# A change to a kernel

A Trainium2 kernel in Tile. Each change is traced through the code before it is run; then its result is given, and at the end why.

## The inputs

From the reference program:

~~~python
D_MODEL = 1024
BATCH = 1
SEQ = 1024
DEPTH = 1
DEC_BATCH = 8
DEC_SEQ = 1
PAST_LEN = 8192
PAGE_SIZE = 128
D_MIX = D_MODEL
N_MIXERS = 4
GROUP_W = D_MIX // N_MIXERS
HEADS_PER_MIXER = 4
HEAD_DIM = GROUP_W // HEADS_PER_MIXER
IN_WIDTH = 8 * GROUP_W
CONV_A_WIDTH = 31
CONV_D_WIDTH = 3
POOL_WINDOWS = (2, 4, 8, 16)
POOL_BUF = max(POOL_WINDOWS) - 1
CHUNK = 128
D_FF = -(-8 * D_MODEL // (3 * 256)) * 256
N_MOD = 6
RMS_EPS = 1e-6
LN_EPS = 1e-5
kernel_name = 'hymba_conv_pool_gmlp_shortconv_decoder'
_first_inputs = setup_inputs
_narrow_inputs = setup_inputs
~~~

The reference program's inputs, by name, type and shape:

~~~text
x_prompt: float32 [1, 1024, 1024]
x_sample: float32 [8, 1, 1024]
c_prompt: float32 [1, 1024]
c_sample: float32 [8, 1024]
state_conv_a: float32 [1, 8, 30, 256]
state_pool_b: float32 [1, 8, 15, 256]
state_conv_d: float32 [1, 8, 2, 256]
w_ada: float32 [1, 1024, 6144]
b_ada: float32 [1, 6144]
g_pre_mix: float32 [1, 1024]
g_post_mix: float32 [1, 1024]
w_in: float32 [1, 1024, 2048]
conv_a_w: float32 [1, 31, 256]
conv_a_b: float32 [1, 256]
ln_a_g: float32 [1, 256]
ln_a_b: float32 [1, 256]
pool_w: float32 [1, 4, 64, 64]
pool_scale: float32 [1, 256]
ln_c_g: float32 [1, 256]
ln_c_b: float32 [1, 256]
sgu_w: float32 [1, 4, 128, 128]
sgu_b: float32 [1, 4, 128]
conv_d_w: float32 [1, 3, 256]
w_out: float32 [1, 1024, 1024]
g_pre_ffn: float32 [1, 1024]
g_post_ffn: float32 [1, 1024]
w_gate: float32 [1, 1024, 2816]
w_up: float32 [1, 1024, 2816]
w_down: float32 [1, 2816, 1024]
~~~

## The kernel

This version passes the check below. Parts that the changes do not touch are left out, as marked.

~~~python
import numpy as np
import concourse.bacc as bacc
import concourse.bass as bass
import concourse.tile as tile
from concourse import mybir
from concourse.bass_utils import run_bass_kernel_spmd
F32 = mybir.dt.float32
F32R = mybir.dt.float32r
I32 = mybir.dt.int32
AF = mybir.ActivationFunctionType
ALU = mybir.AluOpType
P = 128
D = 1024
KD = 8
SEQ = 1024
ND = 8
T = SEQ + ND
GW = 256
DFF = 2816
W = 344
NC = 3
NT = DFF // P
KH = NT // 2
CW = (256, 256, 260, 260)
CO = (0, 256, 512, 772)
CP = (256, 256, 260, 252)
CM = 260
G0 = 512
ORDER_GU = ("P1", "P6", "P5", "P7", "P2", "P3", "P4")
ORDER_DN = ("P1", "P6", "P7", "P4", "P5", "P3", "P2")
NP = 3
RMS_EPS = 1e-6
LN_EPS = 1e-5
VB, VGPRE, VGPOST, VGFFN, VGPF = 0, 48, 56, 64, 72
VCAW, VCAB, VLAG, VLAB, VPS, VCDW, VINVW, VEPS, VW00, VB0 = 80, 142, 144, 146, 148, 150, 156, 158, 159, 161
NV = 163
IN_ORDER = [2, 0, 3, 1]
def build(nc, tc, a, o, dr):
    from contextlib import ExitStack
    ctx = ExitStack()
    with ctx:
        const = ctx.enter_context(tc.tile_pool(name="const", bufs=1))
        big = ctx.enter_context(tc.tile_pool(name="big", bufs=1))
        sm = ctx.enter_context(tc.tile_pool(name="sm", bufs=2))
        pp = ctx.enter_context(tc.tile_pool(name="pp", bufs=8, space=bass.MemoryType.PSUM))
        def psum():
            return pp.tile([P, 512], F32, tag="ps", name="ps")
        tagof, keep, rings = {}, [], {}
        def bt(shape, dt, tag, name):
            t = big.tile(shape, dt, tag=tag, name=name)
            tagof[id(t)] = tag
            keep.append(t)
            return t
        def ring(nm, n=3):
            i = rings.get(nm, 0)
            rings[nm] = (i + 1) % n
            return f"{nm}{i}"
        free = []
        wrs = ["wr0", "wr1", "wr2"]
        def slot(shape, name, dt=F32):
            return bt(shape, dt, free.pop(0), name)
        def drop(*tiles):
            for t in tiles:
                free.append(tagof.pop(id(t)))
        def load(shape, src, name, tag=None):
            t = const.tile(shape, F32, name=name, tag=tag or name)
            nc.sync.dma_start(out=t, in_=src)
            return t
        sides = []
        def step():
            for g in list(sides):
                if next(g, "end") == "end":
                    sides.remove(g)
        def drain(g):
            if g in sides:
                sides.remove(g)
            for _ in g:
                pass
        def put(dst, src, n=2):
            def g():
                for _ in range(n):
                    yield
                nc.sync.dma_start(out=dst, in_=src)
            sides.append(g())
        cs = sm.tile([P, KD, 32], F32, tag="tmp", name="cs", bufs=4)
        nc.sync.dma_start(out=cs, in_=a["c"])
        xk = [big.tile([P, T], F32, tag=f"y{k}", name=f"x{k}") for k in range(KD)]
        def x_load(part):
            for k in range(KD):
                if part == 0:
                    nc.sync.dma_start(out=xk[k][:, 0:2 * W], in_=a["xa"][k])
                else:
                    nc.sync.dma_start(out=xk[k][:, 2 * W:T], in_=a["xb"][k])
        x_load(0)
        vec = load([P, NV], a["vec"], "vec")
        ident = load([P, P], a["ident"], "ident")
        ones = const.tile([P, P], F32, name="ones")
        nc.vector.memset(ones, 1.0)
        def v(i, n=1):
            return vec[:, i:i + n]
        def fetch(src, kt, n):
            raw = bt([P, kt, n], F32, wrs.pop(0), "wr")
            nc.sync.dma_start(out=raw, in_=src)
            return raw
        def split(raw, kt, n, hi=None, lo=None, lo_eng=None):
            if hi is None:
                hi = bt([P, kt, n], F32R, ring("wh"), "wh")
                lo = bt([P, kt, n], F32R, ring("wl"), "wl")
            nc.scalar.copy(out=hi, in_=raw)
            (lo_eng or nc.gpsimd).tensor_tensor(out=lo, in0=raw, in1=hi.bitcast(F32), op=ALU.subtract)
            wrs.append(tagof.pop(id(raw)))
            return hi, lo
        stream = []
        inflight = []
        ready = []
        def add_weights(src, kt=KD, n=P, tags=None, lo_eng=None):
            stream.append((src, kt, n, tags, lo_eng))
        def w_fetch():
            if stream:
                e = stream.pop(0)
                inflight.append((fetch(*e[:3]), e))
        def w_split():
            if not inflight:
                w_fetch()
            raw, (src, kt, n, tags, lo_eng) = inflight.pop(0)
            hi = lo = None
            if tags is not None:
                hi = bt([P, kt, n], F32R, tags[0], "whx")
                lo = bt([P, kt, n], F32R, tags[1], "wlx")
            ready.append(split(raw, kt, n, hi, lo, lo_eng))
        def w_next():
            if inflight or stream:
                w_split()
            w_fetch()
        def w_take():
            if not ready:
                w_next()
            return ready.pop(0)
        def mm3(out, w, x, start, stop, more=False):
            (wh, wl), (xh, xl) = w, x
            nc.tensor.matmul(out, wh, xh, start=start, stop=False, skip_group_check=more)
            nc.tensor.matmul(out, wh, xl, start=False, stop=False, skip_group_check=more)
            nc.tensor.matmul(out, wl, xh, start=False, stop=stop, skip_group_check=more)
        def cols(c):
            return slice(W * c, W * c + W)
        def npc(c):
            return W if c < 2 else W - ND
        DS = slice(W - ND, W)
        sig = sm.tile([P, KD, 32], F32, tag="tmp", name="csig", bufs=4)
        nc.scalar.activation(out=sig, in_=cs, func=AF.Sigmoid)
        csil = const.tile([P, KD, 32], F32, tag="q3", name="csil")
        nc.vector.tensor_tensor(out=csil, in0=cs, in1=sig, op=ALU.mult)
        mod = const.tile([P, 12, 4, 9], F32, name="mod")
        gmul = {}
        for nm in ("g1", "gt1", "g2", "gt2"):
            gmul[nm] = const.tile([P, KD, 9], F32, name=nm)
        def ada_fetch(s, q, start=False):
            if start:
                t = big.tile([P, 2, 4, P], F32, tag=("y8", "y9", "y11", "y13")[q] if s % 2 else f"t{q}", name="adas")
            else:
                t = bt([P, 2, 4, P], F32, wrs.pop(0), "wr")
            nc.sync.dma_start(out=t, in_=a["wada"][s, q])
            return t
        def ada_mm(acc, q, piece):
            for kk in range(2):
                k = 2 * q + kk
                for g in range(4):
                    nc.tensor.matmul(acc[32 * g:32 * g + 32, :P], csil[:, k, :], piece[:, kk, g, :], start=(k == 0), stop=(k == KD - 1))
        def ada_evac(acc, eng):
            st = sm.tile([P, P], F32, tag="ada", name="ada", bufs=1)
            (eng.copy if eng is nc.scalar else eng.tensor_copy)(out=st, in_=acc[:, :P])
            return st
        def ada_turn(st):
            tp = psum()
            nc.tensor.transpose(tp[:, :P], st, ident)
            return tp
        def ada_finish(s, st, tp=None):
            tp = tp or ada_turn(st)
            tv = tp[:, :P].rearrange("p (g r) -> p g r", g=4)[:, :, 0:9]
            nc.vector.tensor_tensor(out=mod[:, s], in0=tv, in1=v(VB + 4 * s, 4)[:, :, None].to_broadcast([P, 4, 9]), op=ALU.add)
            if s < 4:
                t0 = 2 * s
                nc.vector.scalar_tensor_tensor(out=gmul["g1"][:, t0:t0 + 2], in0=mod[:, s, 2:4], scalar=1.0,
                                               in1=v(VGPRE + t0, 2)[:, :, None].to_broadcast([P, 2, 9]), op0=ALU.add, op1=ALU.mult)
            else:
                t = s - 4
                nc.gpsimd.tensor_scalar(out=gmul["gt1"][:, t], in0=mod[:, s, 0], scalar1=v(VGPOST + t), scalar2=None, op0=ALU.mult)
                nc.gpsimd.tensor_scalar(out=gmul["g2"][:, t], in0=mod[:, s, 2], scalar1=1.0, scalar2=v(VGFFN + t),
                                        op0=ALU.add, op1=ALU.mult)
                nc.gpsimd.tensor_scalar(out=gmul["gt2"][:, t], in0=mod[:, s, 3], scalar1=v(VGPF + t), scalar2=None, op0=ALU.mult)
        def ada_rest():
            cur = ada_fetch(4, 0)
            st = None
            for s in range(4, 12):
                for q in range(4):
                    yield
                    if q == 0:
                        acc = psum()
                    ada_mm(acc, q, cur)
                    wrs.append(tagof.pop(id(cur)))
                    if (s, q) != (11, 3):
                        cur = ada_fetch(s + (q + 1) // 4, (q + 1) % 4)
                    if q == 0 and st is not None:
                        ada_finish(s - 1, st)
                st = ada_evac(acc, nc.scalar)
            yield
            ada_finish(11, st)
        def sh1(k):
            return mod[:, k // 2, k % 2]
        def sh2(k):
            return mod[:, 4 + k, 1]
        def newton(vv, y, t, p, out):
            nc.vector.tensor_scalar(out=t.bitcast(I32), in0=vv.bitcast(I32), scalar1=1, scalar2=None, op0=ALU.logical_shift_right)
            nc.vector.tensor_scalar(out=y.bitcast(I32), in0=t.bitcast(I32), scalar1=-1.0, scalar2=float(0x5F3759DF),
                                    op0=ALU.mult, op1=ALU.add)
            nc.vector.tensor_tensor(out=t, in0=y, in1=y, op=ALU.mult)
            nc.vector.tensor_tensor(out=t, in0=vv, in1=t, op=ALU.mult)
            nc.vector.tensor_scalar(out=p, in0=t, scalar1=0.375, scalar2=-1.25, op0=ALU.mult, op1=ALU.add)
            nc.vector.tensor_tensor(out=t, in0=p, in1=t, op=ALU.mult)
            nc.vector.scalar_tensor_tensor(out=y, in0=t, scalar=1.875, in1=y, op0=ALU.add, op1=ALU.mult)
            newton_step(vv, y, t, out)
        def newton_step(vv, y, t, out):
            nc.vector.tensor_tensor(out=t, in0=y, in1=y, op=ALU.mult)
            nc.vector.scalar_tensor_tensor(out=t, in0=vv, scalar=-0.5, in1=t, op0=ALU.mult, op1=ALU.mult)
            nc.vector.scalar_tensor_tensor(out=out, in0=t, scalar=1.5, in1=y, op0=ALU.add, op1=ALU.mult)
        def small_rsqrt(src, n, out, scale, eps):
            m = src.shape[0]
            vv = sm.tile([P, 9], F32, tag="nv", name="nv")[:m, :n]
            y = sm.tile([P, 9], F32, tag="ny", name="ny")[:m, :n]
            t = sm.tile([P, 9], F32, tag="nt", name="nt")[:m, :n]
            p = sm.tile([P, 9], F32, tag="np", name="np")[:m, :n]
            nc.vector.tensor_scalar(out=vv, in0=src, scalar1=scale, scalar2=eps, op0=ALU.mult, op1=ALU.add)
            newton(vv, y, t, p, out)
        def wide_r(S, tag, W=W, root=True):
            ps = psum()
            nc.tensor.matmul(ps[:, :W], ones, S, start=True, stop=True)
            y = sm.tile([P, W], F32, tag="nw1", name="nw1", bufs=1)
            t = sm.tile([P, W], F32, tag="nw2", name="nw2", bufs=1)
            r = vv = const.tile([P, W], F32, tag=tag, name="r")
# ... lines 240 to 244 left out
            else:
                p = sm.tile([P, W], F32, tag="tmp", name="nw3", bufs=4)[:, :W]
# ... lines 247 to 249 left out
        def compact_r(S, n, out):
            nb = -(-n // P)
            offs = [min(P * b, n - P) for b in range(nb)]
            m9 = sm.tile([P, 9], F32, tag="ns", name="ns")
            for b0 in range(0, nb, 4):
                ps = psum()
                bs = range(b0, min(b0 + 4, nb))
                for b in bs:
# ... lines 258 to 260 left out
            r9 = sm.tile([P, 9], F32, tag="nr", name="nr")
            small_rsqrt(m9[:, :nb], nb, r9[:, :nb], 1.0 / D, RMS_EPS)
            yield
            for b0 in range(0, nb, 4):
                ps = psum()
                w0 = 0
                for b in range(b0, min(b0 + 4, nb)):
                    dg = sm.tile([P, P], F32, tag="dg", name="dg")
# ... lines 269 to 275 left out
        def w0_fetch(q):
            w0[q] = fetch(a["w_first"][q], 2, 4 * P)
        def w0_split(q, lo_eng=None):
            hi = lo = None
            if q == 3:
                hi = big.tile([P, 2, 4 * P], F32R, tag="y14", name="w0h")
                lo = big.tile([P, 2, 4 * P], F32R, tag="y15", name="w0l")
            w0[q] = split(w0[q], 2, 4 * P, hi, lo, lo_eng=lo_eng)
        def first_w(j):
            return lambda k: tuple(t[:, k % 2, P * j:P * j + P] for t in w0[k // 2])
        for j, n in enumerate(IN_ORDER):
            w_in[n] = first_w(j)
        def tile_w(w):
            return lambda k: (w[0][:, k], w[1][:, k])
        rx = big.tile([P, 2 * W], F32, tag="y12", name="rx")
        Sx = big.tile([P, 2 * W], F32, tag="y10", name="Sx")
        def x_stat(S, cl, sq_tile, eng):
            for k in range(KD):
                if k == 0:
                    nc.scalar.activation(out=S, in_=xk[k][:, cl], func=AF.Square)
                else:
                    sq = sq_tile(k)
                    nc.scalar.activation(out=sq, in_=xk[k][:, cl], func=AF.Square)
                    eng.tensor_tensor(out=S, in0=S, in1=sq, op=ALU.add)
        def rx_out(dst):
            return lambda ps, t0, n: nc.scalar.copy(out=dst[:, t0:t0 + n], in_=ps[:, :n])
        st_pieces = {}
        def next_slice(s):
            w0_fetch(s)
            for q in range(4):
                st_pieces[s, q] = ada_fetch(s, q, True)
        next_slice(0)
        x_stat(Sx, slice(0, 2 * W), lambda k: big.tile([P, 2 * W], F32, tag=f"y{13 if k % 2 else 11}", name="sqx"), nc.vector)
        comp = compact_r(Sx, 2 * W, rx_out(rx))
        next(comp)
        hh = [big.tile([P, T], F32R, tag=f"h{k}", name=f"hh{k}") for k in range(KD)]
        hl = [big.tile([P, T], F32R, tag=f"h{8 + k}", name=f"hl{k}") for k in range(KD)]
        yt = {}
        def modulate(src, G, S, r, hi, lo, k, c):
            for _ in modulate_steps(src, G, S, r, hi, lo, k, c):
                pass
        def modulate_steps(src, G, S, r, hi, lo, k, c):
            n0 = npc(c)
            tmp = sm.tile([P, W], F32, tag="tmp", name="tmp", bufs=4)
            nc.vector.scalar_tensor_tensor(out=tmp[:, :n0], in0=src[:, :n0], scalar=G[:, k, 0:1], in1=r[:, :n0],
                                           op0=ALU.mult, op1=ALU.mult)
            yield
            nc.scalar.activation(out=hi[:, :n0], in_=tmp[:, :n0], func=AF.Identity, bias=S(k)[:, 0:1])
            nc.vector.scalar_tensor_tensor(out=lo[:, :n0], in0=tmp[:, :n0], scalar=S(k)[:, 0:1], in1=hi[:, :n0].bitcast(F32),
                                           op0=ALU.add, op1=ALU.subtract)
            if c == 2:
                td = sm.tile([P, ND], F32, tag="td", name="td", bufs=2)
                nc.gpsimd.tensor_tensor(out=td, in0=src[:, DS], in1=G[:, k, 1:9], op=ALU.mult)
                nc.gpsimd.tensor_tensor(out=td, in0=td, in1=r[:, DS], op=ALU.mult)
                nc.gpsimd.tensor_tensor(out=td, in0=td, in1=S(k)[:, 1:9], op=ALU.add)
                nc.gpsimd.tensor_copy(out=hi[:, DS], in_=td)
                nc.gpsimd.tensor_tensor(out=lo[:, DS], in0=td, in1=hi[:, DS].bitcast(F32), op=ALU.subtract)
        for j in range(2):
            add_weights(a["w_v"][j], 4, GW, tags=(f"y{8 + 2 * j}", f"y{9 + 2 * j}"))
        for n in (6, 7, 4, 5, 12, 14, 13, 15, 10, 11):
            add_weights(a["w_in"][n])
        for n in range(KD):
            add_weights(a["w_out"][n], tags=(f"h{2 * n - 2}", f"h{2 * n - 1}") if n > 1 else None, lo_eng=nc.gpsimd if n % 2 else nc.vector)
        accs = [(IN_ORDER[j], 0) for j in range(4)] + [(IN_ORDER[j], 1) for j in range(3)]
        first = {}
        def hx(k, c):
            return hh[k][:, cols(c)], hl[k][:, cols(c)]
        def h_tiles(k2, c):
            gs = [h_tile(k, c) for k in k2]
            for g in gs:
                next(g)
            for g in gs:
                next(g, None)
        def h_tile(k, c):
            return modulate_steps(xk[k][:, cols(c)], gmul["g1"], sh1, rx[:, cols(c)] if c < 2 else rx2, hh[k][:, cols(c)], hl[k][:, cols(c)], k, c)
        def ks(s):
            return 2 * s, 2 * s + 1
        acc = psum()
        for q in range(4):
            ada_mm(acc, q, st_pieces.pop((0, q)))
        w0_split(0)
        st = ada_evac(acc, nc.scalar)
        next_slice(1)
        next(comp)
        next_slice(2)
        tp = ada_turn(st)
        next(comp, None)
        ada_finish(0, st, tp)
        for c in range(2):
            h_tiles(ks(0), c)
        for key in accs:
            first[key] = psum()
        for s in range(4):
            for j, (n, c) in enumerate(accs):
                for k in ks(s):
                    mm3(first[n, c][:, :W], w_in[n](k), hx(k, c), k == 0, k == KD - 1)
                if s == 2 and j == 5:
                    Sx2 = sm.tile([P, W], F32, tag="nw1", name="Sx2", bufs=1)
                    x_stat(Sx2, slice(2 * W, T), lambda k: sm.tile([P, W], F32, tag="tmp", name="sqx", bufs=4), nc.vector)
                    rx2 = const.tile([P, W], F32, tag="p3", name="rx2")
                    comp = compact_r(Sx2, W, rx_out(rx2))
                    w_split()
                    w_split()
                if s < 3:
                    if j == 0:
                        w0_split(s + 1)
                        acc = psum()
                    for q in ((0, 1, 2, 3), (0, 1, 2), (0, 1, 2))[s] if j == 1 else (3,) if j == 3 and s else ():
                        ada_mm(acc, q, st_pieces.pop((s + 1, q)))
                    if j == (3 if s else 1):
                        st = ada_evac(acc, nc.scalar)
                    if j == (4 if s else 2):
                        ada_finish(s + 1, st)
                        for cc in range(2):
                            h_tiles(ks(s + 1), cc)
                        if s == 0:
                            next_slice(3)
                            w_fetch()
                            x_load(1)
                        if s == 1:
                            w_fetch()
        sgut = load([P, 4, P], a["sgut"], "sgut", "p0")
        sgub = load([P, 2, P], a["sgub"], "sgub", "q0")
        lnc = load([P, 2, GW], a["lnc"], "lnc", "p2")
        lncg, lncb = lnc[:, 0], lnc[:, 1]
        poolw = load([P, 2, P], a["poolw"], "poolw", "q1")
        icnt = load([P, 2, 16], a["icnt"], "icnt")
        sta = load([P, 2, ND, 31], a["sta"], "sta", "p1")
        stb = load([P, 2, ND, 16], a["stb"], "stb", "q2")
        std = load([P, 2, ND, 3], a["std"], "std")
        nc.gpsimd.affine_select(out=sgut, in_=sgut, pattern=[[0, 4], [1, P]], compare_op=ALU.is_ge, fill=0.0, base=0,
                                channel_multiplier=-1)
        def ytiles(k, th, tl):
            yt[k] = (bt([P, 2, G0], F32R, th, f"ya{k}"), bt([P, 2, T - G0], F32R, tl, f"yb{k}"))
        def y_parts(k, t0, t1):
            for g, (b0, b1) in enumerate(((0, G0), (G0, T))):
                s0, s1 = max(t0, b0), min(t1, b1)
                if s0 < s1:
                    yield yt[k][g][:, 0, s0 - b0:s1 - b0], yt[k][g][:, 1, s0 - b0:s1 - b0], slice(s0 - t0, s1 - t0)
        def y_split(k, src, tk, lo_eng=None):
            for hi, lo, s in y_parts(k, tk.start, tk.stop):
                nc.scalar.copy(out=hi, in_=src[:, s])
                (lo_eng or nc.vector).tensor_tensor(out=lo, in0=src[:, s], in1=hi.bitcast(F32), op=ALU.subtract)
        za, ca = {}, {}
        state = {}
        sg = {}
        def a_start(i):
            za[i] = big.tile([P, 30 + SEQ], F32, tag=f"y{12 + i}", name=f"za{i}")
            nc.gpsimd.memset(za[i][:, 0:30], 0.0)
            sg[i] = big.tile([P, T], F32, tag=f"t{i}", name="sg")
        def gate(i):
            def fn(ps, c):
                nc.scalar.activation(out=sg[i][:, cols(c)], in_=ps[:, :W], func=AF.Sigmoid)
            return fn
        def value(i):
            def fn(ps, c):
                n0 = npc(c)
                nc.vector.tensor_tensor(out=za[i][:, 30 + W * c:30 + W * c + n0], in0=ps[:, :n0], in1=sg[i][:, W * c:W * c + n0], op=ALU.mult)
                if c == 2:
                    nc.vector.tensor_tensor(out=sta[:, i, :, 30], in0=ps[:, DS], in1=sg[i][:, SEQ:T], op=ALU.mult)
            return fn
        def conv_a(per):
            for i in range(2):
                acc = ca[i] = big.tile([P, T], F32, tag=f"y{14 + i}", name=f"ca{i}")
                nc.vector.tensor_scalar(out=acc[:, :SEQ], in0=za[i][:, 0:SEQ], scalar1=v(VCAW + 31 * i), scalar2=v(VCAB + i),
                                        op0=ALU.mult, op1=ALU.add)
                for j in range(1, 31):
                    nc.vector.scalar_tensor_tensor(out=acc[:, :SEQ], in0=za[i][:, j:j + SEQ], scalar=v(VCAW + 31 * i + j),
                                                   in1=acc[:, :SEQ], op0=ALU.mult, op1=ALU.add)
                    if (j - 1) % per[i] == per[i] - 1:
                        yield
                nc.sync.dma_start(out=o["nap"][:, i], in_=za[i][:, SEQ:SEQ + 30])
            nc.sync.dma_start(out=o["nas"], in_=sta[:, :, :, 1:31])
            for i in range(2):
                t = sm.tile([P, ND, 31], F32, tag="nrm", name="cad", bufs=4)
                nc.gpsimd.tensor_tensor(out=t, in0=sta[:, i], in1=v(VCAW + 31 * i, 31)[:, None, :].to_broadcast([P, ND, 31]), op=ALU.mult)
                nc.vector.tensor_reduce(out=ca[i][:, SEQ:T], in_=t, axis=mybir.AxisListType.X, op=ALU.add)
                nc.vector.tensor_scalar(out=ca[i][:, SEQ:T], in0=ca[i][:, SEQ:T], scalar1=v(VCAB + i), scalar2=None, op0=ALU.add)
            yield
            for i in range(2):
                ytiles(i, f"y{12 + i}", f"t{4 + i}")
            nrm = ln_a((0, 1, 2, 3))
            yield from pause(3)
            ln_a_back((0, 1, 2, 3), nrm)
            state["a0"] = True
            yield
            nrm = ln_a((4, 5, 6, 7))
            yield from pause(3)
            ln_a_back((4, 5, 6, 7), nrm)
            yield
            nrm = ln_a((8,))
            yield from pause(5)
            ln_a_back((8,), nrm)
        def pause(n):
            for _ in range(n):
                yield
        def ln_a(grp):
            ng = len(grp)
            m = P if grp[0] < 8 else ND
            mv = sm.tile([P, 4, 2], F32, tag="mv", name="mv")
            rs = sm.tile([P, 4], F32, tag="rs", name="rs")
            pss = []
            for j, b in enumerate(grp):
                if j % 2 == 0:
                    ps = psum()
                o0 = GW * (j % 2)
                pss.append(ps[:, o0:o0 + GW])
                for i in range(2):
                    nc.tensor.transpose(ps[:m, o0 + P * i:o0 + P * i + P], ca[i][:, P * b:P * b + m], ident)
            for j, b in enumerate(grp):
                st = sm.tile([P, 6], F32, tag="bst", name="bst")
                nc.vector.bn_stats(out=st[:m], in_=pss[j][:m])
                nc.vector.bn_aggr(out=mv[:m, j], in_=st[:m])
            small_rsqrt(mv[:m, :ng, 1], ng, rs[:m, :ng], 1.0, LN_EPS)
            nrm = []
            for j, b in enumerate(grp):
                nr = sm.tile([P, GW], F32, tag="nrm", name="nrm", bufs=4)
                nrm.append(nr)
                nc.vector.tensor_scalar(out=nr[:m], in0=pss[j][:m], scalar1=mv[:m, j, 0:1], scalar2=rs[:m, j:j + 1],
                                        op0=ALU.subtract, op1=ALU.mult)
            return nrm
        def ln_a_back(grp, nrm):
            m = P if grp[0] < 8 else ND
            t0 = P * grp[0]
            nn = m * len(grp)
            tk = slice(t0, t0 + nn)
            for i in range(2):
                ps = psum()
                for j, b in enumerate(grp):
                    nc.tensor.transpose(ps[:, P * j:P * j + m], nrm[j][:m, P * i:P * i + P], ident[:m, :m])
                nc.scalar.activation(out=ca[i][:, tk], in_=ps[:, :nn], func=AF.Silu, scale=v(VLAG + i), bias=v(VLAB + i))
                y_split(i, ca[i][:, tk], tk, nc.gpsimd if grp[0] == 8 or i else nc.vector)
        vn, cu = {}, {}
        vds = {}
        def c_start():
            for j in range(2):
                vn[j] = big.tile([P, 4, GW], F32, tag=f"t{2 + j}", name=f"vn{j}")
        def v_units(wv):
            for grp in ((0, 1, 2, 3), (4,), (5, 6, 7), (8,)):
                ng = len(grp)
                m = P if grp[0] < 8 else ND
                mv = sm.tile([P, 4, 2], F32, tag="mv", name="mv")
                rs = sm.tile([P, 4], F32, tag="rs", name="rs")
                pss = []
                for j, b in enumerate(grp):
                    ps = psum()
                    pss.append(ps)
                    for k in range(KD):
# ... lines 524 to 528 left out
                    st = sm.tile([P, 6], F32, tag="bst", name="bst")
# ... lines 530 to 533 left out
                for j, b in enumerate(grp):
                    if b == 8:
                        vds[0] = sm.tile([P, GW], F32, tag="nrm", name="vd", bufs=4)[:ND]
# ... lines 537 to 540 left out
        def uu(i):
            def fn(ps, c):
                if c == 0:
                    cu[i] = big.tile([P, T], F32, tag=f"t{i}", name=f"cu{i}")
                nc.scalar.copy(out=cu[i][:, cols(c)], in_=ps[:, :W])
            return fn
        def sgu(i):
            ytiles(4 + i, f"y{8 + 2 * i}", f"y{9 + 2 * i}")
            for hb in range(2):
                ps = psum()
                for hd in range(2):
                    for b in range(4):
# ... lines 553 to 555 left out
                t = const.tile([P, 4, P], F32, tag="p3", name="sgt")
# ... lines 557 to 559 left out
                if hb == 1:
                    ps = psum()
                    nc.tensor.transpose(ps[:, :ND], vds[0][:, P * i:P * i + P], ident[:ND, :ND])
                    td = sm.tile([P, ND], F32, tag="td", name="td", bufs=2)
                    nc.vector.tensor_scalar(out=td, in0=ps[:, :ND], scalar1=v(VW00 + i), scalar2=v(VB0 + i), op0=ALU.mult, op1=ALU.add)
                    nc.vector.tensor_tensor(out=cu[i][:, SEQ:T], in0=cu[i][:, SEQ:T], in1=td, op=ALU.mult)
                yield
                y_split(4 + i, cu[i][:, 512 * hb:], slice(512 * hb, T), nc.gpsimd) if hb else y_split(4 + i, cu[i][:, :512], slice(0, 512), nc.gpsimd)
        zb = {}
        def bb(i):
            def fn(ps, c):
                if c == 0:
                    zb[i] = big.tile([P, 16 + SEQ], F32, tag="y3" if i else "y0", name="z")
                    nc.vector.memset(zb[i][:, 0:16], 0.0)
                n0 = npc(c)
                nc.scalar.copy(out=zb[i][:, 16 + W * c:16 + W * c + n0], in_=ps[:, :n0])
                if c == 2:
                    nc.scalar.copy(out=stb[:, i, :, 15], in_=ps[:, DS])
            return fn
        def pool(i):
            z = zb[i]
            put(o["nbp"][:, i], z[:, SEQ + 1:SEQ + 16], 1)
            sa = big.tile([P, 16 + SEQ], F32, tag="y1", name="sa")
            sb = big.tile([P, 16 + SEQ], F32, tag="t0" if i else "y2", name="sb")
            n = SEQ + 16
            hp = slice(64, P)
            nc.gpsimd.tensor_tensor(out=sa[:, 1:n], in0=z[:, 1:n], in1=z[:, 0:n - 1], op=ALU.add)
# ... lines 587 to 597 left out
            sd = sm.tile([P, ND], F32, tag="td", name="td", bufs=2)
# ... lines 599 to 601 left out
            t16 = sm.tile([P, 16], F32, tag="t16", name="t16")
# ... lines 603 to 607 left out
            ytiles(2 + i, f"y{4 + 2 * i}", f"y{5 + 2 * i}")
            for src, t0, nn in ((sb[:, 16:528], 0, 512), (sb[:, 528:n], 512, 512), (sd, SEQ, ND)):
                ps = psum()
                nc.tensor.matmul(ps[:, :nn], poolw[:, i], src, start=True, stop=True)
                for hi, lo, s in y_parts(2 + i, t0, t0 + nn):
# ... lines 613 to 618 left out
        def dc(i):
            def fn(ps, c):
                if c == 0:
                    zd[i] = big.tile([P, 2 + SEQ], F32, tag="t3" if i else "t1", name="zd")
                    nc.vector.memset(zd[i][:, 0:2], 0.0)
                n0 = npc(c)
                nc.scalar.copy(out=zd[i][:, 2 + W * c:2 + W * c + n0], in_=ps[:, :n0])
                if c == 2:
                    nc.scalar.copy(out=std[:, i, :, 2], in_=ps[:, DS])
            return fn
        def dh(i):
            def fn(ps, c):
                n0 = npc(c)
                sl = zd[i][:, 2 + W * c:2 + W * c + n0]
                nc.vector.tensor_tensor(out=sl, in0=ps[:, :n0], in1=sl, op=ALU.mult)
                if c == 2:
                    nc.vector.tensor_tensor(out=std[:, i, :, 2], in0=ps[:, DS], in1=std[:, i, :, 2], op=ALU.mult)
            return fn
        def conv_d(i):
            cd[i] = big.tile([P, T], F32, tag="t0" if i else "t2", name="cd")
            put(o["ndp"][:, i], zd[i][:, SEQ:SEQ + 2], 2)
            for dst, src in ((cd[i][:, :SEQ], [zd[i][:, j:j + SEQ] for j in range(3)]), (cd[i][:, SEQ:T], [std[:, i, :, j] for j in range(3)])):
                nc.vector.tensor_scalar(out=dst, in0=src[0], scalar1=v(VCDW + 3 * i), scalar2=None, op0=ALU.mult)
                for j in (1, 2):
                    nc.vector.scalar_tensor_tensor(out=dst, in0=src[j], scalar=v(VCDW + 3 * i + j), in1=dst, op0=ALU.mult, op1=ALU.add)
                yield
            if i == 1:
                put(o["nds"], std[:, :, :, 1:3], 2)
        def db(i):
            def fn(ps, c):
                if c == 0:
                    ytiles(6 + i, f"y{2 * i}", f"y{2 * i + 1}")
                sl = cd[i][:, cols(c)]
                nc.vector.tensor_tensor(out=sl, in0=ps[:, :W], in1=sl, op=ALU.mult)
                y_split(6 + i, sl, cols(c))
            return fn
        def proj(n, c, fn):
            if (n, c) in first:
                ps = first.pop((n, c))
            else:
                ps = psum()
                for k in range(KD):
                    mm3(ps[:, :W], w_in[n](k), hx(k, c), k == 0, k == KD - 1)
                step()
            fn(ps, c)
# ... lines 664 to 692 left out
        for i, _ in enumerate(vu):
# ... lines 694 to 724 left out
        def wo_tile(n):
            while len(wo) <= n:
                wo.append(w_take())
            return wo[n]
        V = nc.vector
        BL = (("P1", "P2"), ("B12", "P3"))
        def room(n):
            while len(free) < n:
                yield
        def compact(S, w, wait=4):
            offs = [min(P * b, w - P) for b in range(-(-w // P))]
            nb = len(offs)
            m9 = sm.tile([P, 9], F32, tag="ns", name="ns")
            ps = psum()
            for b, t0 in enumerate(offs):
                nc.tensor.matmul(ps[:, P * b:P * b + P], S[:, t0:t0 + P], ones, start=True, stop=True)
            V.tensor_copy(out=m9[:, :nb], in_=ps[:, :P * nb].rearrange("p (b j) -> p b j", j=P)[:, :, 0])
            r9 = sm.tile([P, 9], F32, tag="nr", name="nr")
            small_rsqrt(m9[:, :nb], nb, r9[:, :nb], 1.0 / D, RMS_EPS)
            dg = sm.tile([P, 3, P], F32, tag="tmp", name="dg", bufs=4)
            for b in range(nb):
                V.tensor_scalar(out=dg[:, b], in0=ident, scalar1=r9[:, b:b + 1], scalar2=None, op0=ALU.mult)
            yield from pause(wait)
            ps = psum()
            for b, t0 in enumerate(offs):
                skip = P * b - t0
                nc.tensor.matmul(ps[:, t0 + skip:t0 + P], ones, dg[:, b, skip:], start=True, stop=True)
            return ps
        def sq_tile(Q, src, n):
            nc.scalar.activation(out=Q[:, n if n < 2 else 2 + n % 2], in_=src, func=AF.Square)
        def sq_add(Q, n, eng):
            if n % 2 and n > 1:
                eng.tensor_tensor(out=Q[:, 0:2], in0=Q[:, 0:2], in1=Q[:, 2:4], op=ALU.add)
            if n == KD - 1:
                eng.tensor_tensor(out=Q[:, 0], in0=Q[:, 0], in1=Q[:, 1], op=ALU.add)
        def squares(Q, halves, eng, each=1):
            for n2 in range(4):
                nc.scalar.activation(out=Q[:, 0:2] if n2 == 0 else Q[:, 2:4], in_=halves[n2 // 2][:, 2 * (n2 % 2):2 * (n2 % 2) + 2], func=AF.Square)
                sq_add(Q, 2 * n2 + 1, eng)
                yield from pause(each)
        def times_r(out, x, r, w):
            V.tensor_tensor(out=out, in0=x, in1=r[:, None, :w].to_broadcast([P, 4, w]), op=ALU.mult)
        hB, TB = {}, {}
        def split_t(g, p, src, eng):
            yield from room(2)
            w = src.shape[-1]
            hi, lo = slot([P, 4, w], f"th{p}", F32R), slot([P, 4, w], f"tl{p}", F32R)
            nc.scalar.copy(out=hi, in_=src)
            yield
            yield
            eng.tensor_tensor(out=lo, in0=src, in1=hi.bitcast(F32), op=ALU.subtract)
            TB[g, p] = (hi, lo)
# ... lines 777 to 832 left out
        MS = [m for k in range(KH) for m in (k, k + KH)]
        SB, PB, raws = {}, {}, {}
        def s_fetch(m):
            yield from room(2)
            raws[m] = [slot([P, 2, 4 * P], "wraw") for _ in range(2)]
            for t, nm in zip(raws[m], ("w_gate", "w_up")):
                nc.sync.dma_start(out=t.rearrange("p b (k n) -> p (b k) n", n=P), in_=a[nm][m])
        def split_s(name, src, eng):
            yield from room(1)
            t = slot([P, 2, 4 * P], name, F32R)
            nc.scalar.copy(out=t[:, 0], in_=src)
            eng.tensor_tensor(out=t[:, 1], in0=src, in1=t[:, 0].bitcast(F32), op=ALU.subtract)
            return t
        def plain_build(i):
            m = MS[i]
            if m not in raws:
                yield from s_fetch(m)
            for r in range(2):
                for b in range(2):
                    PB[m, r, b] = yield from split_s("plain", raws[m][r][:, b], nc.gpsimd)
                    yield
                drop(raws[m][r])
            yield from s_fetch(MS[i + 1])
        def s_build(i):
# ... lines 857 to 861 left out
            s1, s2, s3, s4 = (const.tile([P, 4 * P], F32, tag=f"p{q}", name="ssum") for q in range(4))
            def first(p, src, eng):
                SB[m, p] = yield from split_s(f"s{p}", src, eng)
                yield from pause(2)
            yield from first("P1", a11, nc.gpsimd)
            V.tensor_tensor(out=s1, in0=a21, in1=a22, op=ALU.add)
            V.tensor_tensor(out=s2, in0=s1, in1=a11, op=ALU.subtract)
            yield from first("P6", s2, nc.gpsimd)
            yield from first("P5", s1, V)
            V.tensor_tensor(out=s3, in0=a11, in1=a21, op=ALU.subtract)
            yield from first("P7", s3, nc.gpsimd)
            if i + 1 < NT:
                yield from s_fetch(MS[i + 1])
            yield from first("P2", a12, V)
            V.tensor_tensor(out=s4, in0=a12, in1=s2, op=ALU.subtract)
            drop(ra)
            yield from first("P3", s4, nc.gpsimd)
            yield from first("P4", a22, V)
            drop(rb)
        KO = (4, 5, 2, 3, 6, 7, 0, 1)
        free.extend(["t0", "t1", "t2", "t3", "h0", "h1", "h14", "h15"])
        w_next()
        for c in range(4):
# ... lines 885 to 890 left out
            Q = slot([P, 4, w], "sq")
            held = {}
            def out_mm(n, part):
                if n not in held:
                    held[n] = psum()
                o0 = (c % 2) * w
                for i, k in list(enumerate(KO))[part]:
                    x = yt[k][c // 2]
                    mm3(held[n][:, :w], tile_w(wo_tile(n))(k), (x[:, 0, o0:o0 + w], x[:, 1, o0:o0 + w]), i == 0, i == KD - 1)
            for n in range(KD):
# ... lines 901 to 916 left out
                G = gmul["gt1"]
# ... lines 918 to 926 left out
                def builders():
                    yield from pause(6)
                    for i in range(NP):
                        yield from plain_build(i)
                sides.append(builders())
        ev, at = {}, {}
        def act_tile(m):
            if m not in at:
                at[m] = slot([P, 2, 2, CM], "act")
                nc.gpsimd.memset(at[m][:, :, 0, CW[0]:], 0.0)
            return at[m]
        def wait_for(*keys):
            for d, k in keys:
                while k not in d:
                    step()
        def plain_unit(m, c):
# ... lines 943 to 946 left out
            t = act_tile(m)
            bank = [psum(), psum()]
            for r in range(2):
                for b in range(2):
                    wait_for((PB, (m, r, b)), (TB, (g, BL[j][b])))
                    s, (th, tl) = PB[m, r, b], TB[g, BL[j][b]]
                    for k in range(4):
                        mm3(bank[r][:, :w], (s[:, 0, P * k:P * k + P], s[:, 1, P * k:P * k + P]), (th[:, k], tl[:, k]), b == 0 and k == 0, b == 1 and k == 3)
                    step()
                if r == 0:
                    sg = sm.tile([P, CM], F32, tag="nrm", name="sg", bufs=4)[:, :w]
                    nc.scalar.activation(out=sg, in_=bank[0][:, :w], func=AF.Silu)
            V.tensor_tensor(out=t[:, j, g, :w], in0=bank[1][:, :w], in1=sg, op=ALU.mult)
        def gu_mm(bank, m, p, g, start):
            s, (th, tl) = SB[m, p], TB[g, p]
            for k in range(4):
                mm3(bank[:, :CW[2 * g]], (s[:, 0, P * k:P * k + P], s[:, 1, P * k:P * k + P]), (th[:, k], tl[:, k]), start and k == 0, k == 3, not start)
        def gu_unit(m, p, g):
            w = CW[2 * g]
            if p == "P1":
                ev[m, g] = e = {}
                e["s1"] = sm.tile([P, CM], F32, tag="nrm", name="s1", bufs=4)[:, :w]
                e["u2"] = sm.tile([P, W], F32, tag="tmp", name="u2", bufs=4)[:, :w]
                e["u3"] = const.tile([P, CM], F32, tag=f"q{g}", name="u3")[:, :w]
                e["sg"] = const.tile([P, CM], F32, tag=f"q{2 + g}", name="sg")[:, :w]
            e = ev[m, g]
            b = {"P1": "X", "P2": "X", "P6": "Y", "P7": "Y", "P4": "Y", "P5": "W", "P3": "W"}[p]
            first = p in ("P1", "P6", "P5")
            if first:
                e[b] = psum()
            gu_mm(e[b], m, p, g, first)
            ps = e[b][:, :w]
            if p == "P1":
# ... lines 980 to 1031 left out
        def sums():
            for g, key in ((0, (1, "P2")), (1, (1, "P3"))):
                while key not in TB:
                    yield
                yield from t_sums(g)
        steps = [(p, k) for p in ORDER_DN for k in range(KH)]
        raw, S2, T2 = {}, {}, {}
        SSRC = {"P6": 1, "P7": 2, "P5": 0, "P3": 3}
        TSRC = {"P1": ("a", None), "P6": ("t", 1), "P7": ("t", 2), "P4": ("t", 3), "P5": ("t", 0), "P3": ("b", 1), "P2": ("b", 0)}
        def d_load(i):
            p, k = steps[i]
            while k not in stored or p in SSRC and k not in summed:
                yield
            yield from room(2)
            raw[i] = x = slot([P, 2, 520], "draw")
            src = dr["s", k][:, SSRC[p]] if p in SSRC else a["w_down"][k + (KH if p != "P1" else 0), :, (512 if p == "P4" else 0):(1024 if p == "P4" else 512)]
            nc.sync.dma_start(out=x[:, 0, :512], in_=src)
            nm, j = TSRC[p]
            src = dr[nm, k] if j is None else dr[nm, k][:, j]
            nc.sync.dma_start(out=x[:, 1].rearrange("p (g n) -> p g n", g=2), in_=src)
        def d_make(i):
            k = steps[i][1]
            yield from room(2)
            x = raw.pop(i)
            s, t = slot([P, 2, 512], "ds", F32R), slot([P, 2, 520], "dt", F32R)
            nc.scalar.copy(out=t[:, 0], in_=x[:, 1])
            nc.scalar.copy(out=s[:, 0], in_=x[:, 0, :512])
            part[i] = k, x, s, t
        def d_low(i):
            k, x, s, t = part.pop(i)
            V.tensor_tensor(out=t[:, 1], in0=x[:, 1], in1=t[:, 0].bitcast(F32), op=ALU.subtract)
            (V if k % 2 else nc.gpsimd).tensor_tensor(out=s[:, 1], in0=x[:, 0, :512], in1=s[:, 0].bitcast(F32), op=ALU.subtract)
            drop(x)
            S2[i], T2[i] = s, t
        def d_mm(bank, i, mp, g, start, stop, more=False):
            s, t, w = S2[i], T2[i], CW[2 * g]
            mm3(bank[:, :w], (s[:, 0, P * mp:P * mp + P], s[:, 1, P * mp:P * mp + P]), (t[:, 0, CM * g:CM * g + w], t[:, 1, CM * g:CM * g + w]), start, stop, more)
        part = {}
        def feeder():
# ... lines 1071 to 1076 left out
                    yield
                else:
                    yield from d_make(make)
                    if make - 1 in part:
                        d_low(make - 1)
                    make += 1
                    yield
                    if now[0] + 3 > make:
                        d_low(make - 1)
            for i in list(part):
                d_low(i)
        now, LEAD = [0], [6]
        fd = feeder()
        sides.append(sums())
        pm = MS[:NP]
        seq = [(m, c) for m in pm[:2] for c in range(2)] + [(m, 2) for m in pm[:2]] + [(m, c) for m in pm[2:] for c in range(3)] + [(m, 3) for m in pm]
        for q, (m, c) in enumerate(seq):
            if q == len(seq) - NP - 2:
                sides.append(s_build(NP))
            plain_unit(m, c)
            if c == 1 and m == pm[-1]:
                drop(*TB.pop((0, "B12")))
            if c == 3:
                drop(*(PB.pop((m, r, b)) for r in range(2) for b in range(2)))
                if m >= KH:
                    sides.append(pair_store(m - KH))
        drop(*TB.pop((1, "B12")))
        for i in range(NP, NT):
            m = MS[i]
            last = i + 1 == NT
            while not free:
                step()
            act_tile(m)
            if last:
                sides.append(fd)
            for j, p in enumerate(ORDER_GU):
                for g in range(2):
                    wait_for((SB, (m, p)), (TB, (g, p)))
                    gu_unit(m, p, g)
                    if j == 0 and g == 0 and not last:
                        sides.append(s_build(i + 1))
                    if last:
                        drop(*TB.pop((g, p)))
                    step()
                drop(SB.pop((m, p)))
            if m >= KH:
                sides.append(pair_store(m - KH))
        C = {}
        GT = gmul["gt2"]
        def final(c, lo, hi, wait, ends=False):
            w, n0 = CW[c], CP[c]
            yield from room(3)
            x1 = [slot([P, 4, w], "x1") for _ in range(2)]
            for i in range(2):
                nc.sync.dma_start(out=x1[i], in_=dr["x", c, i])
            Q = slot([P, 4, w], "sq")
            yield from squares(Q, (lo, hi), V, 0)
            for i, t in enumerate((lo, hi)):
                for n in range(4):
                    nc.scalar.mul(out=t[:, n, :n0], in_=t[:, n, :n0], mul=GT[:, 4 * i + n, 0:1])
                if c == 3:
                    nc.gpsimd.tensor_tensor(out=t[:, :, n0:], in0=t[:, :, n0:], in1=GT[:, 4 * i:4 * i + 4, 1:9], op=ALU.mult)
            yield from pause(wait)
            r = yield from compact(Q[:, 0], w, 3)
            drop(Q)
            for i, t in enumerate((lo, hi)):
                times_r(t, t, r, w)
                yield
                nc.gpsimd.tensor_tensor(out=x1[i], in0=x1[i], in1=t, op=ALU.add)
            yield
            for i in range(2):
                yield
                nc.sync.dma_start(out=o[f"y{c // 2}"][c % 2, i], in_=x1[i])
            drop(*x1, lo, hi)
        BANK = {"P1": "X", "P6": "Y", "P7": "Y", "P4": "Y", "P5": "W", "P3": "W"}
        for p in ORDER_DN[:-1]:
            first = p in ("P1", "P6", "P5")
            if first:
                banks = [psum() for _ in range(8)]
            nm = {"P1": "s1", "P6": "u2", "P7": "u3", "P4": "c21", "P5": "u3", "P3": "u2"}[p]
            for k in range(KH):
                i = now[0]
                while i not in S2:
                    step()
                for u in range(8):
                    g, q = u // 4, u % 4
                    w = CW[2 * g]
                    d_mm(banks[u], i, q, g, first and k == 0, k == KH - 1, not first)
                    if k == KH - 1:
                        if q == 0 and p in ("P1", "P6", "P7", "P4"):
                            while not free:
                                step()
                            C[nm, g] = slot([P, 4, w], nm)
                        ps, dst = banks[u][:, :w], C[nm, g][:, q]
                        if p == "P1":
                            if q % 2:
                                nc.scalar.copy(out=dst, in_=ps)
                            else:
                                V.tensor_copy(out=dst, in_=ps)
                        else:
                            V.tensor_tensor(out=dst, in0=ps, in1=dst if p in ("P5", "P3") else C["s1", g][:, q], op=ALU.add)
                    if u == 3:
                        now[0] = i
                        step()
                now[0] = i + 1
                drop(S2.pop(i), T2.pop(i))
                step()
            if p == "P4":
                LEAD[0] = 14
        sides.append(final(3, C["u2", 1], C["u3", 1], 5))
        base = now[0]
        banks = [psum() for _ in range(4)]
        for k in range(KH):
            while base + k not in S2:
                step()
            w = CW[2]
            for q in range(4):
                d_mm(banks[q], base + k, q, 1, k == 0, k == KH - 1)
                if k == KH - 1:
                    V.tensor_tensor(out=C["s1", 1][:, q], in0=banks[q][:, :w], in1=C["s1", 1][:, q], op=ALU.add)
            if k == 3:
                sides.append(final(1, C["u2", 0], C["u3", 0], 6))
            step()
        sides.append(final(2, C["s1", 1], C["c21", 1], 3))
        w = CW[0]
        while len(free) < 3:
            step()
        x1 = [slot([P, 4, w], "x1") for _ in range(2)]
        for i in range(2):
            nc.sync.dma_start(out=x1[i], in_=dr["x", 0, i])
        Q = slot([P, 4, w], "sq")
        c21 = C["c21", 0]
        for q in range(4):
            ps = psum()
            for k in range(KH):
                d_mm(ps, base + k, q, 0, k == 0, k == KH - 1)
                if k in (3, 7):
                    step()
            s1 = C["s1", 0][:, q]
            V.tensor_tensor(out=s1, in0=ps[:, :w], in1=s1, op=ALU.add)
            if q == 0:
                for n in range(4):
                    sq_tile(Q, c21[:, n], n)
                    sq_add(Q, n, nc.gpsimd)
                    nc.scalar.mul(out=c21[:, n], in_=c21[:, n], mul=GT[:, 4 + n, 0:1])
            sq_tile(Q, s1, 4 + q)
            sq_add(Q, 4 + q, V)
            nc.scalar.mul(out=s1, in_=s1, mul=GT[:, q, 0:1])
            if q < 3:
                step()
        while sides:
            step()
        r = None
        gen = compact(Q[:, 0], w, 0)
        try:
            while True:
                next(gen)
# ... lines 1234 to 1242 left out
def _layout(inp):
# ... lines 1244 to 1251 left out
    tiles = []
# ... lines 1253 to 1271 left out
    for off, nm in ((VGPRE, "g_pre_mix"), (VGPOST, "g_post_mix"), (VGFFN, "g_pre_ffn"), (VGPF, "g_post_ffn")):
        vec[:, off:off + 8] = f(nm)[0].reshape(8, P).T
    vec[:, VCAW:VCAW + 62] = f("conv_a_w")[0].reshape(31, 2, P).transpose(2, 1, 0).reshape(P, 62)
    for off, nm in ((VCAB, "conv_a_b"), (VLAG, "ln_a_g"), (VLAB, "ln_a_b"), (VPS, "pool_scale")):
        vec[:, off:off + 2] = f(nm)[0].reshape(2, P).T
    vec[:, VCDW:VCDW + 6] = f("conv_d_w")[0].reshape(3, 2, P).transpose(2, 1, 0).reshape(P, 6)
# ... lines 1278 to 1289 left out
    def st(nm, n):
        s = np.zeros((P, 2, ND, n), np.float32)
        s[..., :n - 1] = f(nm)[0].reshape(ND, n - 1, 2, P).transpose(3, 2, 0, 1)
        return s
# ... lines 1294 to 1301 left out
OUTS = {"y0": (2, 2, P, 4, CW[0]), "y1": (2, 2, P, 4, CW[2]), "nap": (P, 2, 30), "nbp": (P, 2, 15), "ndp": (P, 2, 2), "nas": (P, 2, ND, 30),
        "nbs": (P, 2, ND, 15), "nds": (P, 2, ND, 2), "nv": (ND, GW)}
def kernel(**inputs):
    arrays = _layout(inputs)
    nc = bacc.Bacc("TRN2", target_bir_lowering=False, num_devices=1, dynamic_dma_scratch_size=1024)
    a = {k: nc.dram_tensor(f"in_{k}", w.shape, F32, kind="ExternalInput").ap() for k, w in arrays.items()}
    o = {k: nc.dram_tensor(f"out_{k}", s, F32, kind="ExternalOutput").ap() for k, s in OUTS.items()}
    dr = {}
    for c in range(4):
        for i in range(2):
            dr["x", c, i] = nc.dram_tensor(f"x1_{c}_{i}", (P, 4, CW[c]), F32, kind="Internal").ap()
    for k in range(KH):
        dr["a", k] = nc.dram_tensor(f"a_{k}", (P, 2, CM), F32, kind="Internal").ap()
        dr["s", k] = nc.dram_tensor(f"s_{k}", (P, 4, 4 * P), F32, kind="Internal").ap()
        dr["b", k] = nc.dram_tensor(f"b_{k}", (P, 2, 2, CM), F32, kind="Internal").ap()
        dr["t", k] = nc.dram_tensor(f"t_{k}", (P, 4, 2, CM), F32, kind="Internal").ap()
# ... lines 1318 to 1323 left out
    sa = lambda nm: r[nm].transpose(2, 3, 1, 0).reshape(1, ND, r[nm].shape[3], GW)
    return (y[None, :SEQ].copy(), y[SEQ:, None].copy(), pr("out_nap"), pr("out_nbp"), pr("out_ndp"),
            sa("out_nas"), sa("out_nbs"), sa("out_nds"), r["out_nv"].reshape(1, ND, 1, GW))
~~~

## The check

Each version is built for the chip and then run in the instruction-level simulator with its race detector on. The run must end, and the outputs must be finite and agree with the reference within bounds. A version can fail by a data race, a semaphore race, a deadlock, NaN or inf, wrong values, a read of memory that it has not written, or a refusal by the build. The simulator fills memory that was never written with NaN and refuses most reads of bytes that still belong to an earlier tile. Tile gives a tile its slot at its first write; tiles of one tag take their slots in the order in which the code first writes them, while other ready work may be reordered; a deadlock over slots is found when the kernel is built.

## Change 1, to the kernel above

~~~diff
--- before.py
+++ after.py
@@ -42,9 +42,14 @@
         const = ctx.enter_context(tc.tile_pool(name="const", bufs=1))
         big = ctx.enter_context(tc.tile_pool(name="big", bufs=1))
         sm = ctx.enter_context(tc.tile_pool(name="sm", bufs=2))
-        pp = ctx.enter_context(tc.tile_pool(name="pp", bufs=8, space=bass.MemoryType.PSUM))
+        pp = ctx.enter_context(tc.tile_pool(name="pp", bufs=1, space=bass.MemoryType.PSUM))
         def psum():
-            return pp.tile([P, 512], F32, tag="ps", name="ps")
+            return pp.tile([P, 512], F32, tag="ps", name="ps", bufs=6)
+        def psum_two():
+            return pp.tile([P, 1024], F32, tag="pc", name="pc", bufs=1)
+        def psum_eight():
+            two = psum_two()
+            return [psum() for _ in range(6)] + [two[:, :512], two[:, 512:]]
         tagof, keep, rings = {}, [], {}
         def bt(shape, dt, tag, name):
             t = big.tile(shape, dt, tag=tag, name=name)
@@ -436,12 +441,13 @@
             return fn
         def conv_a(per):
             for i in range(2):
-                acc = ca[i] = big.tile([P, T], F32, tag=f"y{14 + i}", name=f"ca{i}")
-                nc.vector.tensor_scalar(out=acc[:, :SEQ], in0=za[i][:, 0:SEQ], scalar1=v(VCAW + 31 * i), scalar2=v(VCAB + i),
+                ca[i] = big.tile([P, T], F32, tag=f"y{14 + i}", name=f"ca{i}")
+                acc = psum_two()
+                nc.vector.tensor_scalar(out=acc, in0=za[i][:, 0:SEQ], scalar1=v(VCAW + 31 * i), scalar2=v(VCAB + i),
                                         op0=ALU.mult, op1=ALU.add)
                 for j in range(1, 31):
-                    nc.vector.scalar_tensor_tensor(out=acc[:, :SEQ], in0=za[i][:, j:j + SEQ], scalar=v(VCAW + 31 * i + j),
-                                                   in1=acc[:, :SEQ], op0=ALU.mult, op1=ALU.add)
+                    nc.vector.scalar_tensor_tensor(out=acc if j < 30 else ca[i][:, :SEQ], in0=za[i][:, j:j + SEQ],
+                                                   scalar=v(VCAW + 31 * i + j), in1=acc, op0=ALU.mult, op1=ALU.add)
                     if (j - 1) % per[i] == per[i] - 1:
                         yield
                 nc.sync.dma_start(out=o["nap"][:, i], in_=za[i][:, SEQ:SEQ + 30])
@@ -1152,7 +1158,7 @@
         for p in ORDER_DN[:-1]:
             first = p in ("P1", "P6", "P5")
             if first:
-                banks = [psum() for _ in range(8)]
+                banks = psum_eight()
             nm = {"P1": "s1", "P6": "u2", "P7": "u3", "P4": "c21", "P5": "u3", "P3": "u2"}[p]
             for k in range(KH):
                 i = now[0]
~~~

### Trace

**Step 1. The hunks.**
- Pool hunk: `pp` goes to `bufs=1`. Tag `ps` ([128,512] F32, one bank) gets `bufs=6` where it had 8. New tag `pc` ([128,1024] F32) gets `bufs=1`. `psum_eight()` returns six `ps` tiles and two halves of a `pc` tile.
- `conv_a` hunk: the running sum moves from `ca[i]` (SBUF, tags `y14`/`y15`) to a `pc` tile. Tap 30 writes `ca[i][:, :SEQ]`.
- Down-projection hunk: `banks = psum_eight()` for P1, P6 and P5. The final `banks = [psum() for _ in range(4)]` is unchanged.

**Step 2. PSUM space.** A `ps` tile is 512 × 4 = 2048 bytes, one bank. Six make 12288 bytes. A `pc` tile is 1024 × 4 = 4096 bytes, two banks. The sum is 16384 bytes, and the Trainium skill's PSUM page gives 16 KiB in 8 banks per partition. The space fits exactly, with no bank shared between the tags.

**Step 3. Operands of the new `conv_a`.** Is a Vector op with `in1=acc` in PSUM and `out=acc` in PSUM legal? `in0` is `za[i]` in SBUF, so only one tensor input is PSUM. The scalar `v(...)` is a [P,1] pointer into SBUF. The PSUM page permits one PSUM tensor input and 4-byte writes; F32 satisfies both. The advanced-details page says that one instruction may read several PSUM banks; of a two-bank write by VectorE that page does not say more. `acc` has width 1024, equal to SEQ, and `za[i][:, 30:1054]` ends at 30 + 1024. Shapes agree.

**Step 4. Who writes `ca[i]` before it is read?** Trip j=1 writes `acc`, and so do trips up to j=29. Trip j=30 gives `out=ca[i][:, :SEQ]` with `in1=acc`. Columns SEQ:T are written by `tensor_reduce(out=ca[i][:, SEQ:T])`. `ln_a` then reads blocks 0 to 7 and 8, all under that name. The first write of `acc` is the `tensor_scalar` over all 1024 columns, so nothing unwritten is read. With `bufs=1`, i=1 takes the `pc` slot after i=0's tap 30. No instruction of i=0 waits on i=1, so that place closes.

**Step 5. The down projection.** The banks of P1 are six `ps` tiles and two halves. `banks[6][:, :w]` with w=260 (g=1) stays in one bank, and `banks[7]` starts at column 512, the second bank. The first matmul of each has `start=True`, which clears bits only in its own 2 KiB bank, so halves 6 and 7 do not disturb each other. At k = KH−1 = 10 each bank is evacuated. P6's second `pc` tile waits for those evacuations, which need P1's own matmuls. P7 and P4 reuse P6's banks through the same handles. No cycle appears in these lines.

**Step 6. Every other place that holds many `ps` tiles.** `v_units` holds at most four products at once (its middle is left out). `gu_unit` allocates X, Y and W for g=0 and g=1, six in all; its evacuations are left out, so nothing is concluded there. `ln_a` holds two. `plain_unit` holds two. The prologue holds `first`, which needs a count.

**Step 7. The prologue count.** `accs = [(IN_ORDER[j], 0) for j in range(4)] + [(IN_ORDER[j], 1) for j in range(3)]` has 4 + 3 = 7 keys, and `for key in accs: first[key] = psum()` makes seven tiles. Each is written by `mm3(first[n, c][:, :W], ..., k == 0, k == KD - 1)` for s = 0, 1, 2, 3, so each is accessed from k=0 (s=0) to k=7 (s=3), and then read by `fn(ps, c)` in `proj`. In the old code, seven accumulators and one `acc`/transpose tile filled exactly eight slots. Now there are six.

**Step 8. Slots by hand in s=0.** Tiles from before (ada `acc`, `tp`, the `compact_r` tiles) have readers that do not depend on `first`, so they release. First writes in code order:
- j=0: `first[2,0]`, slot 1.
- j=1: `first[0,0]`, slot 2; then the ada `acc` for slice 1, slot 3, evacuated by `ada_evac` and released.
- j=2: `first[3,0]`; then `ada_finish(1, st)` calls `ada_turn`, one more tile, read into `mod` and released.
- j=3, 4, 5: `first[1,0]`, `first[2,1]`, `first[0,1]`. Six accumulators now own six slots.
- j=6: `first[3,1]` needs a seventh slot.

**Step 9. Can one of the six be released first?** The release of a tile follows all its accessors. For `first[2,0]` these include the s=3 matmuls with k = 6, 7. Could other ready work be moved ahead of the blocked j=6 matmuls? The s=1 matmuls of the six accumulators need `hh[2]`, `hh[3]`, which come from slice 1, finished in s=0. The s=2 matmuls need `hh[4]`, `hh[5]` from `h_tiles(ks(2), cc)`, which follow `ada_finish(2, st)`. That reads the ada `acc` allocated at s=1, j=0 and first written at s=1, j=1. It carries tag `ps` and comes after `first[3,1]` in first-write order.

**Step 10. The cycle.** `first[3,1]` waits for a slot. A slot waits for an accumulator's s=3 matmuls (k = 6, 7). Those wait, in their accumulation chain, for s=2 (k = 4, 5), whose operands need `gmul["g1"]` and `mod` of slice 2. Slice 2 needs the s=1 ada `acc`, which waits for a slot behind `first[3,1]`. Even if that order were ignored, this `acc` finds six slots held by accumulators and none free. Reordering cannot open it.

**Step 11. Might the two `pc` banks help?** `psum()` draws only on tag `ps`, and tag `pc` has its own slot. In this phase `pc` is idle but unreachable from `first`. The diff leaves `accs` and `first[key] = psum()` untouched. No exit remains.

**Step 12. Weighing.** The SBUF and PSUM operands of the moved convolution and the eight-bank set for the down projection hold by steps 3 to 5. The certain fault is the seven accumulators on six slots, in the first projection, before either altered consumer runs. It holds on every schedule, so the forecast is that slot allocation finds the circular wait during the build: a deadlock.

Verdict before the run: it deadlocks (chance of passing: 3 in 100).

### Result

The version deadlocked.

~~~text
DeadlockException: Deadlock detected!
Tile ps_286 (needed by I-402, InstMatmult from kernel.py::146) is waiting for a slot of tag 'ps' (without tag= or offset=, a tile's tag is its name) of pool 'pp' (bufs=6); all of that tag's slots are held by ps_280, ps_281, ps_282, ps_283, ps_284, ps_285.
Tile wr_887 (needed by I-888, InstDMACopy from kernel.py::108) is waiting for a slot of tag 'wr0' of pool 'big' (bufs=1); all of that tag's slots are held by wr_364.
If the tiles on a line above must be live at the same time, raise bufs= for their tag or give some of them another tag.
  line 1324, in kernel: with tile.TileContext(nc) as tc:
~~~

## Trying a fix

Steps 7 to 10 found this fault. `ps_286` is the seventh accumulator, `first[3, 1]`, first written at I-402 through `mm3`; `ps_280` to `ps_285` are the six before it, on the six slots of `bufs=6`. The repair must lodge two accumulators in the idle `pc` banks.

~~~diff
--- before.py
+++ after.py
@@ -369,6 +369,7 @@
         for c in range(2):
             h_tiles(ks(0), c)
-        for key in accs:
-            first[key] = psum()
+        two = psum_two()
+        for j, key in enumerate(accs):
+            first[key] = two[:, 512 * j:512 * j + 512] if j < 2 else psum()
         for s in range(4):
             for j, (n, c) in enumerate(accs):
~~~

Five accumulators take `ps` slots and two take the `pc` banks, so one `ps` slot is left for the `ada` tiles, as in the passing version. The keys in `pc` are (2, 0) and (0, 0), likely the gate and value behind `za[0]`, which `conv_a` needs anyway before it takes `pc`. Each half has its own bank for `start`. The remaining risk is a left-out place, likely around `out_mm` and `held`, that keeps more than six `ps` tiles open. Chance of passing: 77 in 100.

The patched version passed the check.

The run confirms that the prologue fits with two accumulators in `pc`; the patched version was not run on a chip. The patch cures the fault for the check, and keeps the PSUM running sum and `psum_eight`. It makes the first `pc` write of `conv_a` wait for the reads of both halves. The cause's "must lodge two accumulators" is too strong: a shorter `accs` would also lower the demand, though with five keys the block under `s == 2 and j == 5`, which makes `rx2`, would have to move. The forecast guessed at left-out lines for the two keys and `held`.

## Why change 1 failed

Tiles of one tag get slots in the order of their first writes, and a slot comes back only after the last access of its tile. The check states the order of the slots, and Tile makes the release depend on all accessors. Together they decide the case: an accumulator cannot return its slot before its k = 7 matmuls, and their operands depend on a short-lived `ps` tile that is first written later than the seventh accumulator. Before the change, `bufs=8` provided seven slots plus one. The wr_887 line is likely a consequence, an earlier fetch whose later work sits behind the blocked tile.

On a chip. The build stops while the instructions are being ordered, so no program exists and nothing reaches a chip.

The trace in hindsight. The forecast was right. Steps 7 to 10 decided it. Step 6 left `gu_unit` open and leaned on left-out lines of `v_units`. The pass of the patched version settles both for the build and the simulator, as it does the two-bank Vector writes left open in step 3 and the `psum_eight` reading of step 5, since it keeps those lines. The wr0 wait was not foreseen, but it does not change the cause.

To carry over. When a PSUM tag loses slots so that another tag can have banks, recount at every untouched caller of that tag how many tiles are live at once, including the short-lived one on which the accumulators' later operands depend.
